# A change to a kernel

A Trainium2 kernel in Tile for eight cores. Each change is traced through the code before it is run; then its result is given, and at the end why.

## The inputs

From the reference program:

~~~python
D_MODEL = 2048
BATCH = 1
SEQ = 256
DEPTH = 1
MLSTM_HEADS = 4
MLSTM_QK_DIM = 256
MLSTM_V_DIM = 512
MLSTM_QK_WIDTH = MLSTM_HEADS * MLSTM_QK_DIM
MLSTM_WIDTH = MLSTM_HEADS * MLSTM_V_DIM
CHUNK = 64
N_GATE_COLS = 4 * MLSTM_HEADS
LRU_WIDTH = D_MODEL
LRU_BLOCKS = 16
LRU_BLOCK_DIM = LRU_WIDTH // LRU_BLOCKS
LRU_C = 8.0
CONV_W = 4
CONV_LEFT = 2
N_DIR = 2
NORM_EPS = 1e-6
N_IN = 2 * MLSTM_QK_WIDTH + 3 * MLSTM_WIDTH + N_GATE_COLS + 2 * LRU_WIDTH + 2 * D_MODEL
kernel_name = "hybrid_mlstm_rglru_gated_parallel_encoder"
_drawn_inputs = setup_float32
def setup_float32(seed: int = 0) -> dict:
    key = jax.random.key(0)
    ks = jax.random.split(key, 16)
    f32 = jnp.float32
    nrm = lambda k, shape, scale: jax.random.normal(k, shape, f32) * scale
    x = jax.random.normal(ks[0], (BATCH, SEQ, D_MODEL), f32)
    norm_g = 1.0 + nrm(ks[1], (DEPTH, D_MODEL), 0.02)
    w_in = nrm(ks[2], (DEPTH, D_MODEL, N_IN), D_MODEL ** -0.5)
    i_bias = nrm(ks[3], (DEPTH, 2 * MLSTM_HEADS), 0.1)
    f_bias = 3.0 + 3.0 * jax.random.uniform(ks[4], (DEPTH, 2 * MLSTM_HEADS), f32)
    b_if = jnp.concatenate([i_bias, f_bias], axis=-1)
    head_g = 1.0 + nrm(ks[5], (DEPTH, MLSTM_WIDTH), 0.02)
    conv_w = nrm(ks[6], (DEPTH, CONV_W, LRU_WIDTH), CONV_W ** -0.5)
    conv_b = nrm(ks[7], (DEPTH, LRU_WIDTH), 0.02)
    w_rg = nrm(ks[8], (DEPTH, N_DIR, 2, LRU_BLOCKS, LRU_BLOCK_DIM, LRU_BLOCK_DIM), LRU_BLOCK_DIM ** -0.5)
    b_rg = nrm(ks[9], (DEPTH, N_DIR, 2, LRU_WIDTH), 0.02)
    u = jax.random.uniform(ks[10], (DEPTH, N_DIR, LRU_WIDTH), f32, 0.9, 0.999)
    lru_lambda = jnp.log(u) - jnp.log1p(-u)
    w_branch_a = nrm(ks[11], (DEPTH, MLSTM_WIDTH, D_MODEL), MLSTM_WIDTH ** -0.5)
    w_branch_b = nrm(ks[12], (DEPTH, LRU_WIDTH, D_MODEL), LRU_WIDTH ** -0.5)
    w_out = nrm(ks[13], (DEPTH, D_MODEL, D_MODEL), D_MODEL ** -0.5)
    final_g = 1.0 + nrm(ks[14], (D_MODEL,), 0.02)
    return {"x": x, "norm_g": norm_g, "w_in": w_in, "b_if": b_if, "head_g": head_g,
            "conv_w": conv_w, "conv_b": conv_b, "w_rg": w_rg, "b_rg": b_rg,
            "lru_lambda": lru_lambda, "w_branch_a": w_branch_a, "w_branch_b": w_branch_b,
            "w_out": w_out, "final_g": final_g}
def setup_float32(seed=0):
    import zlib
    import numpy as np
    out = dict(_drawn_inputs(seed))
    spreads = {}
    factors = {'norm_g': 4.261, 'head_g': 8.0, 'b_rg': 8.0, 'final_g': 2.783}
    for name, (base, spread) in spreads.items():
        noise = np.random.default_rng([zlib.crc32(name.encode()), seed]).standard_normal(out[name].shape)
        drawn = base * np.exp(spread * noise) if base else spread * noise
        out[name] = __import__('jax').numpy.asarray(drawn.astype(out[name].dtype))
    for name, factor in factors.items():
        out[name] = (out[name] * factor).astype(out[name].dtype)
    return out
def setup_inputs():
    return {k: jnp.asarray(v).astype(jnp.bfloat16) for k, v in setup_float32(0).items()}
~~~

## The kernel

This version passes the check below.

~~~python
import concourse.bass as bass
from concourse import mybir
from concourse.kernels.custom_comms.operand import DstId, remote_transfer
from concourse.libnrt import (
    PhysicalAddress,
    get_dma_mask_from_physical,
    logical_to_physical_core_id,
)
GROUPS = [list(range(8))]
RANK = ("core_a", "core_b", "hbm")
BF = mybir.dt.bfloat16
F32 = mybir.dt.float32
F32R = mybir.dt.float32r
ALU = mybir.AluOpType
ACT = mybir.ActivationFunctionType
P = 128
EPS = 1e-6
NEG = -1e30
DEPTH = 3
def input_shard_spec():
    return {
        "head_g": (None, RANK),
        "conv_w": (None, None, RANK),
        "conv_b": (None, RANK),
        "w_rg": (None, None, None, RANK, None, None),
        "b_rg": (None, None, None, RANK),
        "lru_lambda": (None, None, RANK),
        "w_branch_a": (None, None, RANK),
        "w_branch_b": (None, None, RANK),
        "w_out": (None, None, RANK),
        "final_g": (RANK,),
    }
def _phys(arm):
    return [
        logical_to_physical_core_id(q, arm.node_id_4 & 1, trn_type="TRN2")
        for q in range(128)
    ]
def _to(arm, rank, mask, sem, src, dst):
    lg = arm.logical % 128
    pd = _phys(arm)[lg - lg % 8 + rank]
    reach = get_dma_mask_from_physical(arm.pa.phys, pd)
    mask = mask & reach
    assert mask, (lg, rank)
    pa = PhysicalAddress.from_phys(pd)
    return remote_transfer(
        dst_ids=[DstId(rid=pa.rid, pnc=pa.pnc)],
        dma_engine_mask=mask,
        remote_sem=sem.sem,
        src=src,
        dst=dst,
    )
def kernel(tc, ins, outs):
    nc = tc.nc
    out = outs[0]
    POOL = mybir.EngineType.Pool
    with (
        tc.sbuf_pool(name="sb", bufs=1) as sb,
        tc.sbuf_pool(name="wp", bufs=1) as wp,
        tc.psum_pool(name="pj", bufs=3) as pj,
        tc.psum_pool(name="tp", bufs=2) as tp,
        tc.psum_pool(name="ms", bufs=3) as ms,
    ):
        def T(shape, dt, name):
            return sb.tile(shape, dt, name=name)
        qk = T([P, 2, 2, 256], F32R, "qk")
        ssr = T([P, 2], F32, "ssr")
        Ya = T([P, 8, 512], BF, "Ya")
        Yb = T([P, 8, 512], BF, "Yb")
        Mg = [T([P, 8, P], BF, f"Mg{i}") for i in range(4)]
        Rt = [T([P, 8, 256], BF, f"Rt{t}") for t in range(2)]
        Rs = [T([P, 8, 2 + t], F32, f"Rs{t}") for t in range(2)]
        with tc.collective(
            replica_groups=GROUPS,
            shared_outs=[t[:] for t in [qk, ssr, Ya, Yb] + Mg + Rt + Rs],
            sems=12,
        ) as cc, tc.manual_schedule():
            _body(tc, nc, ins, out, cc, T, wp, pj, tp, ms, qk, ssr, Ya, Yb, Mg, Rt, Rs, POOL)
def _body(tc, nc, ins, out, cc, T, wp, pj, tp, ms, qk, ssr, Ya, Yb, Mg, Rt, Rs, POOL):
    early = tc.sbuf_pool(name="early", bufs=1)
    eb = early.__enter__()
    def E(shape, dt, name):
        return eb.tile(shape, dt, name=name)
    V, S, G, PE = nc.vector, nc.scalar, nc.gpsimd, nc.tensor
    AX = mybir.AxisListType
    sems = cc.sems
    x = ins["x"][0].rearrange("(t p) d -> p t d", p=P)
    win = ins["w_in"][0].rearrange("(k p) n -> p k n", p=P)
    xt = E([P, 2, 2048], BF, "xt")
    def xload(eng, c0, c1):
        eng.dma_start(out=xt[:, :, c0:c1], in_=x[:, :, c0:c1])
    ng = E([16, P], BF, "ng")
    nc.scalar.dma_start(out=ng[:], in_=ins["norm_g"][0].rearrange("(k p) -> k p", p=P))
    xload(nc.sync, 0, 256)
    xload(nc.sync, 256, 512)
    xload(nc.sync, 512, 1024)
    xload(nc.scalar, 1024, 1536)
    pid = nc.sync.partition_id()
    wt_ = E([P, P], BF, "wt_")
    V.memset(wt_[:], 1.0)
    pidv = nc.vector.partition_id()
    pidg = nc.gpsimd.partition_id()
    wps = pj.tile([P, P], F32, name="p")
    def warmup(n):
        for _ in range(n):
            PE.matmul(wps[:], lhsT=wt_[:], rhs=wt_[:], start=True, stop=True)
    vr = T([24, P], BF, "vr")
    r2 = lambda ap: ap.rearrange("(b p) -> b p", p=P)
    loads = []
    def load(dst, src, after=None):
        i = nc.sync.dma_start(out=dst, in_=src)
        for dep in ([loads[-DEPTH if len(loads) > 17 else -DEPTH - 1]] if len(loads) >= DEPTH + 1 else []) + ([after] if after else []):
            tc.add_manual_dep(
                i.ins, dep.ins.name,
                mybir.DependencyInfo(mybir.DependencyClass.Sync, mybir.DependencyReason.DATA),
                reason="bounded number of loads in flight, behind exchanges that are due")
        loads.append(i)
        return i
    wsl = [wp.tile([P, 16, 256], BF, name=f"w{i}") for i in range(6)]
    def whalf(slot, view, h, after=None):
        load(wsl[slot][:, h * 8:h * 8 + 8], view[:, h * 8:h * 8 + 8], after)
    def wload(slot, view, after=None):
        whalf(slot, view, 0, after)
        whalf(slot, view, 1)
        return wsl[slot]
    def cols(base):
        return win[:, :, bass.ds(pid * 256 + base, 256)]
    def rows(name):
        return ins[name][0].rearrange("(k p) n -> p k n", p=P)
    wxb = wsl[1]
    for q in range(4):
        if q == 2:
            xload(nc.sync, 1536, 2048)
        load(wxb[:, q * 4:q * 4 + 4], cols(8208)[:, q * 4:q * 4 + 4])
    wzb = wsl[3]
    for q in range(4):
        load(wzb[:, q * 4:q * 4 + 4], cols(10256)[:, q * 4:q * 4 + 4])
    wv = E([P, 16, 272], BF, "wv")
    load(wv[:, :, 256:272], win[:, :, 8192:8208])
    for q in range(4):
        load(wv[:, q * 4:q * 4 + 4, 0:256], cols(2048)[:, q * 4:q * 4 + 4])
    wqk = wsl[2]
    vqk = win[:, :, bass.ds((pid % 2) * 1024 + (pid // 2) * 256, 256)]
    for q in range(4):
        load(wqk[:, q * 4:q * 4 + 4], vqk[:, q * 4:q * 4 + 4])
    wrg = T([P, 2, 2, 2, P], BF, "wrg")
    for d in range(2):
        load(wrg[:, d], ins["w_rg"][0, d].rearrange("g b c e -> c g b e"))
    wo = wload(4, cols(4096))
    wz = wload(5, cols(6144))
    idb = T([P, P], BF, "idb")
    idf = T([P, P], F32, "idf")
    zf = T([P, P], F32, "zf")
    ones_b = T([P, P], BF, "ones_b")
    up = T([P, P], BF, "up")
    lo = T([P, P], BF, "lo")
    mkF = T([P, 256], F32, "mkF")
    mkB = T([P, 256], F32, "mkB")
    quart = T([P, 1], F32, "quart")
    mhalf = T([P, 2], F32, "mhalf")
    sq = T([P, 3, 2], F32, "sq")
    warm = T([P, 1], F32, "warm")
    G.memset(ones_b[:], 1.0)
    G.memset(quart[:], 0.25 + 2.0 ** -25)
    G.memset(mhalf[:], -0.5)
    G.memset(sq[:], 0.0)
    S.activation(warm[:], quart[:], ACT.Softplus)
    G.affine_select(out=idb[:], in_=ones_b[:], pattern=[[-1, P]], compare_op=ALU.is_equal,
                    fill=0.0, base=0, channel_multiplier=1)
    G.dma_start(out=vr[20:24], in_=ins["lru_lambda"][0].rearrange("d (b p) -> (d b) p", p=P))
    G.dma_start(out=vr[2:10], in_=ins["conv_w"][0].rearrange("t (b p) -> (t b) p", p=P))
    G.dma_start(out=vr[10:12], in_=r2(ins["conv_b"][0]))
    G.dma_start(out=vr[12:20], in_=ins["b_rg"][0].rearrange("d g (b p) -> (d g b) p", p=P))
    G.dma_start(out=vr[0:2], in_=r2(ins["head_g"][0]))
    bif = T([P, 16], BF, "bif")
    G.dma_start(out=bif[:], in_=ins["b_if"][0].partition_broadcast(P))
    fg = T([P, 256], BF, "fg")
    G.dma_start(out=fg[:], in_=ins["final_g"][:].partition_broadcast(P))
    G.tensor_copy(idf[:], idb[:])
    id2 = T([P, P], BF, "id2")
    G.tensor_tensor(out=id2[:], in0=idb[:], in1=idb[:], op=ALU.add)
    G.affine_select(out=up[:], in_=ones_b[:], pattern=[[1, P]], compare_op=ALU.is_ge,
                    fill=0.0, base=0, channel_multiplier=-1)
    G.affine_select(out=lo[:], in_=ones_b[:], pattern=[[-1, P]], compare_op=ALU.is_ge,
                    fill=0.0, base=0, channel_multiplier=1)
    xpad = T([P, 2, 260], F32, "xpad")
    G.memset(xpad[:], 0.0)
    warmup(16)
    gp = ms.tile([P, 64], BF, name="m")
    PE.transpose(gp[:, 0:16], ng[:], idb[:16, :16])
    gcol = T([P, 16], F32, "gcol")
    V.tensor_copy(gcol[:], gp[:, 0:16])
    hT = T([P, 16, 256], BF, "hT")
    hR = E([P, 16, 256], F32R, "hR")
    junk = [E([P, 1024], BF, f"junk{i}") for i in range(2)]
    pts = [tp.tile([P, 4, 256], BF, name="t") if i < 2 else ms.tile([P, 4, 256], BF, name="m") for i in range(4)]
    def transposes(k4):
        for kk in range(4):
            c = (k4 * 4 + kk) * P
            for t in range(2):
                PE.transpose(pts[k4][:, kk, t * P:(t + 1) * P], xt[:, t, c:c + P], idb[:])
    def evacs(dst, k4, k0=0, k1=4, on_act=None):
        for kk in range(k0, k1):
            k = k4 * 4 + kk
            if k4 % 2 if on_act is None else on_act:
                S.activation(dst[:, k, :], pts[k4][:, kk, :], ACT.Copy, scale=gcol[:, k:k + 1])
            else:
                V.tensor_scalar(dst[:, k, :], pts[k4][:, kk, :], gcol[:, k:k + 1], None, op0=ALU.mult)
    def sumsq_s(t, h, c0, c1):
        S.activation(junk[0][:, 0:c1 - c0], xt[:, t, c0:c1], ACT.Square, accum_out=sq[:, h, t:t + 1])
    def sumsq_v(t, h, c0, c1):
        xv = xt[:, t, c0:c1]
        V.scalar_tensor_tensor(out=junk[1][:, 0:c1 - c0], in0=xv, scalar=1.0, in1=xv,
                               op0=ALU.mult, op1=ALU.mult, accum_out=sq[:, h, t:t + 1])
    pxb = [pj.tile([P, 256], F32, name="p") for _ in range(2)]
    def xbmm(k0, k1):
        for c in range(2):
            for k in range(k0, k1):
                PE.matmul(pxb[c][:], lhsT=wxb[:, k, c * P:(c + 1) * P], rhs=hT[:, k, :],
                          start=(k == 0), stop=(k == 15))
    for k4 in range(3):
        transposes(k4)
    evacs(hT, 0)
    evacs(hT, 1)
    sumsq_v(1, 0, 0, 1024)
    evacs(hT, 2)
    xbmm(0, 4)
    xbmm(4, 8)
    transposes(3)
    sumsq_s(0, 0, 0, 1024)
    evacs(hT, 3, on_act=False)
    xbmm(8, 12)
    PE.transpose(gp[:, 32:56], vr[:], idb[:24, :24])
    xbmm(12, 16)
    sumsq_s(1, 1, 1024, 2048)
    sumsq_s(0, 1, 1024, 1536)
    sumsq_v(0, 2, 1536, 2048)
    rst = T([P, 2], F32, "rst")
    V.tensor_reduce(out=rst[:], in_=sq[:].rearrange("p h t -> p t h"), axis=AX.X, op=ALU.add)
    V.tensor_scalar(rst[:], rst[:], 1.0 / 2048, EPS, op0=ALU.mult, op1=ALU.add)
    vec = T([P, 24], F32, "vec")
    V.tensor_copy(vec[:], gp[:, 32:56])
    lam = vec[:, 20:24]
    brh = T([P, 8], F32, "brh")
    V.tensor_scalar(brh[:], vec[:, 12:20], 0.5, None, op0=ALU.mult)
    hg4 = T([P, 2], F32, "hg4")
    V.tensor_scalar(hg4[:], vec[:, 0:2], 0.25, None, op0=ALU.mult)
    rstd = T([P, 2], F32, "rstd")
    G.tensor_tensor(out=rstd[:], in0=rst[:], in1=mhalf[:], op=ALU.pow)
    G.memset(zf[:], 0.0)
    G.memset(mkF[:], 0.0)
    G.memset(mkB[:], 0.0)
    G.affine_select(out=mkF[:, P:], in_=zf[:], pattern=[[-1, P]], compare_op=ALU.is_ge,
                    fill=NEG, base=0, channel_multiplier=1)
    G.affine_select(out=mkB[:, :P], in_=zf[:], pattern=[[1, P]], compare_op=ALU.is_ge,
                    fill=NEG, base=0, channel_multiplier=-1)
    class Proj:
        def __init__(self, w, rhs=hT):
            self.ps = pj.tile([P, 2, 256], F32, name="p")
            self.w, self.rhs = w, rhs
        def mm(self, c, k0=0, k1=16):
            for k in range(k0, k1):
                PE.matmul(self.ps[:, c, :], lhsT=self.w[:, k, c * P:(c + 1) * P], rhs=self.rhs[:, k, :],
                          start=(k == 0), stop=(k == 15))
    pzb = Proj(wzb)
    pzb.mm(0, 0, 8)
    rp = ms.tile([P, 256], F32, name="m")
    for t in range(2):
        PE.transpose(rp[:, t * P:(t + 1) * P], rstd[:, t:t + 1].to_broadcast([P, P]), idf[:])
    pzb.mm(0, 8, 16)
    pzb.mm(1)
    evacs(hR, 1)
    evacs(hR, 3, 0, 2)
    rrow = T([P, 256], F32, "rrow")
    V.tensor_copy(rrow[:], rp[:])
    rrow2 = rrow[:].unsqueeze(1).to_broadcast([P, 2, 256])
    for b in range(2):
        V.tensor_tensor(out=xpad[:, b, 2:258], in0=pxb[b][:], in1=rrow[:], op=ALU.mult)
    vg = [pj.tile([P, 272], F32, name="p") for _ in range(2)]
    for t in range(2):
        for k in range(16):
            PE.matmul(vg[t][:], lhsT=hT[:, k, t * P:(t + 1) * P], rhs=wv[:, k, :],
                      start=(k == 0), stop=(k == 15))
    xc = T([P, 2, 256], BF, "xc")
    acc = [T([P, 2, 256], F32, f"acc{i}") for i in range(2)]
    cw = lambda t, b: vec[:, 2 + 2 * t + b:3 + 2 * t + b]
    for b in range(2):
        S.activation(acc[0][:, b], xpad[:, b, 0:256], ACT.Identity, scale=cw(0, b),
                     bias=vec[:, 10 + b:11 + b])
    le = T([P, 4], F32, "le")
    S.activation(le[:], lam, ACT.Softplus, scale=-1.0)
    evacs(hR, 3, 2, 4)
    evacs(hR, 0)
    for b in range(2):
        V.scalar_tensor_tensor(out=acc[1][:, b], in0=xpad[:, b, 1:257], scalar=cw(1, b),
                               in1=acc[0][:, b], op0=ALU.mult, op1=ALU.add)
    for b in range(2):
        V.scalar_tensor_tensor(out=acc[0][:, b], in0=xpad[:, b, 2:258], scalar=cw(2, b),
                               in1=acc[1][:, b], op0=ALU.mult, op1=ALU.add)
    for b in range(2):
        V.scalar_tensor_tensor(out=xc[:, b], in0=xpad[:, b, 3:259], scalar=cw(3, b),
                               in1=acc[0][:, b], op0=ALU.mult, op1=ALU.add)
    hc = T([P, 4], F32, "hc")
    V.tensor_scalar(hc[:], le[:], -4.0, None, op0=ALU.mult)
    xo = T([P, 2, 256], BF, "xo")
    G.tensor_copy(xo[:], xt[:, :, bass.ds(pidg * 256, 256)])
    fl = lambda t_: t_[:].rearrange("p c s -> p (c s)")
    def evac(ps, name):
        e = T([P, 2, 256], BF, name)
        V.tensor_tensor(out=e[:], in0=ps[:], in1=rrow2, op=ALU.mult)
        return e
    def tanh_half(e, name):
        t_ = T([P, 2, 256], BF, name)
        S.activation(t_[:], e[:], ACT.Tanh, scale=0.5)
        return t_
    zb = evac(pzb.ps, "zb")
    evacs(hR, 2)
    vb = [T([P, 256], BF, f"vb{t}") for t in range(2)]
    S.activation(vb[0][:], vg[0][:, 0:256], ACT.Copy, scale=rstd[:, 0:1])
    wR = E([P, 16, 256], F32R, "wR")
    G.tensor_copy(wR[:, 0:4, :], wqk[:, 0:4, :])
    S.copy(wR[:, 4:8, :], wqk[:, 4:8, :])
    G.tensor_copy(wR[:, 8:12, :], wqk[:, 8:12, :])
    S.copy(wR[:, 12:16, :], wqk[:, 12:16, :])
    gt = T([P, 2, 4], F32, "gt")
    for t in range(2):
        V.scalar_tensor_tensor(out=gt[:, t, :], in0=vg[t][:, bass.ds(pidv // 2 + 256, 4, step=4)],
                               scalar=rstd[:, t:t + 1], in1=bif[:, bass.ds(pidv // 2, 4, step=4)],
                               op0=ALU.mult, op1=ALU.add)
    ig, fgt = gt[:, :, 0:2], gt[:, :, 2:4]
    fe = T([P, 2, 2], F32, "fe")
    S.activation(fe[:], fgt, ACT.Softplus, scale=-1.0)
    S.activation(vb[1][:], vg[1][:, 0:256], ACT.Copy, scale=rstd[:, 1:2])
    lfs = T([P, 3, 2, 2], BF, "lfs")
    lr = T([P, 2, 2], F32, "lr")
    V.tensor_copy(lfs[:, 0], fe[:])
    V.tensor_tensor(out=lr[:], in0=fe[:], in1=lfs[:, 0], op=ALU.subtract)
    V.tensor_copy(lfs[:, 1], lr[:])
    V.tensor_tensor(out=lfs[:, 2], in0=lr[:], in1=lfs[:, 1], op=ALU.subtract)
    th = T([P, 2, 2, 512], F32, "th")
    a = T([P, 2, 512], F32, "a")
    def gates(g):
        for d in range(2):
            gp2 = ms.tile([P, 2, 256], F32, name="m")
            for b in range(2):
                PE.matmul(gp2[:, b, :], lhsT=wrg[:, d, g, b, :], rhs=xc[:, b, :], start=True, stop=True)
            for b in range(2):
                S.activation(th[:, d, g, b * 256:(b + 1) * 256], gp2[:, b, :], ACT.Tanh,
                             scale=0.5, bias=brh[:, d * 4 + g * 2 + b:d * 4 + g * 2 + b + 1])
    tzb = tanh_half(zb, "tzb")
    pqk = Proj(wR, hR)
    pqk.mm(0)
    gates(0)
    bp = ms.tile([P, 2, 2, 3], F32, name="m")
    part = lambda t, d: lfs[:, :, t, d]
    PE.matmul(bp[:, 0, 0, :], lhsT=up[:], rhs=part(0, 0), start=True, stop=True)
    PE.matmul(bp[:, 1, 0, :], lhsT=up[:], rhs=part(1, 0), start=True, stop=False)
    PE.matmul(bp[:, 1, 0, :], lhsT=ones_b[:], rhs=part(0, 0), start=False, stop=True)
    PE.matmul(bp[:, 1, 1, :], lhsT=lo[:], rhs=part(1, 1), start=True, stop=True)
    PE.matmul(bp[:, 0, 1, :], lhsT=lo[:], rhs=part(0, 1), start=True, stop=False)
    PE.matmul(bp[:, 0, 1, :], lhsT=ones_b[:], rhs=part(1, 1), start=False, stop=True)
    bc = T([P, 2, 2], F32, "bc")
    V.tensor_reduce(out=bc[:], in_=bp[:], axis=AX.X, op=ALU.add)
    ac = T([P, 2, 2], F32, "ac")
    V.tensor_tensor(out=ac[:], in0=ig, in1=bc[:], op=ALU.add)
    pqk.mm(1, 0, 4)
    ap_ = ms.tile([P, 2, 256], F32, name="m")
    for d in range(2):
        for t in range(2):
            PE.transpose(ap_[:, d, t * P:(t + 1) * P],
                         ac[:, t, d:d + 1].to_broadcast([P, P]), idf[:])
    for d in range(2):
        for b in range(2):
            sl = slice(b * 256, (b + 1) * 256)
            h_ = hc[:, d * 2 + b:d * 2 + b + 1]
            S.activation(a[:, d, sl], th[:, d, 0, sl], ACT.Exp, scale=h_, bias=h_)
    pqk.mm(1, 4, 16)
    am = T([P, 4, 256], F32, "am")
    wt = gm = am
    mrow = T([P, 4], F32, "mrow")
    nm = T([P, 4], F32, "nm")
    den = T([P, 4], F32, "den")
    blocks = [
        (0, 0, 0, slice(0, P), mkF[:, P:]),
        (1, 0, 1, slice(0, 256), mkF[:]),
        (2, 1, 0, slice(0, 256), mkB[:]),
        (3, 1, 1, slice(P, 256), mkB[:, :P]),
    ]
    for i, d, j, r, mk in blocks:
        V.tensor_tensor(out=am[:, i, r], in0=ap_[:, d, r], in1=mk, op=ALU.add)
    mqk = T([P, 2, 256], F32R, "mqk")
    imqk = V.tensor_tensor(out=mqk[:], in0=pqk.ps[:], in1=rrow2, op=ALU.mult)
    for i, d, j, r, mk in blocks:
        V.tensor_reduce(out=mrow[:, i:i + 1], in_=am[:, i, r], axis=AX.X, op=ALU.max)
    V.tensor_scalar(mrow[:], mrow[:], 0.0, None, op0=ALU.max)
    V.tensor_scalar(nm[:], mrow[:], -1.0, None, op0=ALU.mult)
    bd = bc[:].rearrange("p t d -> p d t")
    em = T([P, 4], F32, "em")
    V.tensor_tensor(out=em[:].rearrange("p (d t) -> p d t", d=2),
                    in0=bd, in1=mrow[:].rearrange("p (d t) -> p d t", d=2), op=ALU.subtract)
    early.__exit__(None, None, None)
    late = tc.sbuf_pool(name="late", bufs=1)
    lb = late.__enter__()
    def L(shape, dt, name):
        return lb.tile(shape, dt, name=name)
    for arm in tc.SwitchCoreId([POOL], n=256):
        r = arm.logical % 8
        cc.remote_dma_fused([
            _to(arm, r, 0x00FF, sems[0], mqk[:], qk[:, r & 1]),
            _to(arm, r ^ 1, 0xFF00, sems[0], mqk[:], qk[:, r & 1]),
        ])
    cc.wait_inc(sems[0], 16, acquire=[qk[:]])
    wga = wload(1, cols(12304), after=imqk)
    wgb = wload(0, cols(14352))
    wbb = wsl[2]
    whalf(2, rows("w_branch_b"), 0)
    for i, d, j, r, mk in blocks:
        S.activation(wt[:, i, r], am[:, i, r], ACT.Exp, bias=nm[:, i:i + 1])
    S.activation(em[:], em[:], ACT.Exp)
    a2 = T([P, 2, 512], F32, "a2")
    for d in range(2):
        V.scalar_tensor_tensor(out=a2[:, d], in0=a[:, d], scalar=1.0, in1=a[:, d],
                               op0=ALU.min, op1=ALU.mult)
    gates(1)
    gzb = L([P, 512], BF, "gzb")
    V.scalar_tensor_tensor(out=gzb[:], in0=fl(tzb), scalar=1.0, in1=fl(zb), op0=ALU.add, op1=ALU.mult)
    S.activation(a2[:, 0], a2[:, 0], ACT.Sqrt, bias=quart[:], scale=-0.25)
    u = T([P, 2, 512], F32, "u")
    xcf = xc[:].rearrange("p b s -> p (b s)")
    po = Proj(wo)
    po.mm(0)
    po.mm(1, 0, 7)
    sp = ms.tile([P, 2, 256], F32, name="m")
    for j in range(2):
        for dt in range(2):
            PE.matmul(sp[:, j, :], lhsT=qk[:, 0, dt, j * P:(j + 1) * P], rhs=qk[:, 1, dt, :],
                      start=(dt == 0), stop=(dt == 1))
    po.mm(1, 7, 16)
    for i, d, j, r, mk in blocks:
        V.scalar_tensor_tensor(out=gm[:, i, r], in0=sp[:, j, r], scalar=1.0 / 16, in1=wt[:, i, r],
                               op0=ALU.mult, op1=ALU.mult, accum_out=den[:, i:i + 1])
    V.scalar_tensor_tensor(out=nm[:], in0=den[:], scalar=-1.0, in1=den[:], op0=ALU.mult, op1=ALU.max)
    V.tensor_tensor(out=nm[:], in0=nm[:], in1=em[:], op=ALU.max)
    rd = T([P, 4], F32, "rd")
    V.reciprocal(rd[:], nm[:])
    pm = L([P, 2, 256], BF, "pm")
    V.tensor_scalar(pm[:, 0, :], gm[:, 2, :], rd[:, 2:3], None, op0=ALU.mult)
    V.tensor_scalar(pm[:, 1, :], gm[:, 1, :], rd[:, 1:2], None, op0=ALU.mult)
    V.scalar_tensor_tensor(out=pm[:, 0, :P], in0=gm[:, 0, :P], scalar=rd[:, 0:1], in1=pm[:, 0, :P],
                           op0=ALU.mult, op1=ALU.add)
    V.scalar_tensor_tensor(out=pm[:, 1, P:], in0=gm[:, 3, P:], scalar=rd[:, 3:4], in1=pm[:, 1, P:],
                           op0=ALU.mult, op1=ALU.add)
    pz = Proj(wz)
    pz.mm(0, 0, 14)
    ptp = tp.tile([P, 2, 256], BF, name="t")
    for s in range(2):
        for j in range(2):
            PE.transpose(ptp[:, s, j * P:(j + 1) * P], pm[:, j, s * P:(s + 1) * P], idb[:])
    pT = L([P, 2, 256], BF, "pT")
    S.copy(pT[:], ptp[:])
    pz.mm(0, 14, 16)
    pz.mm(1, 0, 4)
    hp = ms.tile([P, 2, 256], F32, name="m")
    for c in range(2):
        for s in range(2):
            PE.matmul(hp[:, c, :], lhsT=vb[s][:, c * P:(c + 1) * P], rhs=pT[:, s, :],
                      start=(s == 0), stop=(s == 1))
    hsq = L([P, 2, 256], BF, "hsq")
    S.activation(hsq[:], hp[:], ACT.Square)
    S.activation(a2[:, 1], a2[:, 1], ACT.Sqrt, bias=quart[:], scale=-0.25)
    hl = T([P, 2, 512], F32, "hl")
    def scan_in(d):
        V.scalar_tensor_tensor(out=u[:, d], in0=th[:, d, 1], scalar=1.0, in1=xcf, op0=ALU.add, op1=ALU.mult)
        V.tensor_tensor(out=u[:, d], in0=u[:, d], in1=a2[:, d], op=ALU.mult)
    def scan(d):
        for b in range(2):
            sl = slice(b * 256, (b + 1) * 256)
            rev = slice(None, None, -1 if d else 1)
            V.tensor_tensor_scan(out=hl[:, d, sl][:, rev], data0=a[:, d, sl][:, rev],
                                 data1=u[:, d, sl][:, rev], initial=0.0, op0=ALU.mult, op1=ALU.add)
    scan_in(0)
    scan(0)
    o = evac(po.ps, "o")
    to = tanh_half(o, "to")
    pz.mm(1, 4, 12)
    sp2 = ms.tile([P, 2], F32, name="m")
    for j in range(2):
        for c in range(2):
            PE.matmul(sp2[:, j:j + 1], lhsT=hsq[:, c, j * P:(j + 1) * P], rhs=ones_b[:, 0:1],
                      start=(c == 0), stop=(c == 1))
    pz.mm(1, 12, 16)
    ssl = T([P, 2], F32, "ssl")
    issl = V.tensor_copy(ssl[:], sp2[:])
    for arm in tc.SwitchCoreId([POOL], n=256):
        r = arm.logical % 8
        cc.remote_dma_fused([_to(arm, r ^ 1, 0xFFFF, sems[1], ssl[:], ssr[:])])
    cc.wait_inc(sems[1], 16, acquire=[ssr[:]])
    whalf(2, rows("w_branch_b"), 1, after=issl)
    whalf(3, rows("w_branch_a"), 0)
    scan_in(1)
    hn = T([P, 2], F32, "hn")
    V.tensor_tensor(out=hn[:], in0=ssl[:], in1=ssr[:], op=ALU.add)
    V.tensor_scalar(hn[:], hn[:], 1.0 / 512, EPS, op0=ALU.mult, op1=ALU.add)
    hr = T([P, 2], F32, "hr")
    G.tensor_tensor(out=hr[:], in0=hn[:], in1=mhalf[:], op=ALU.pow)
    scan(1)
    hb = T([P, 512], F32, "hb")
    V.tensor_tensor(out=hb[:], in0=hl[:, 0], in1=hl[:, 1], op=ALU.add)
    yb = L([P, 512], BF, "yb")
    iyb = V.scalar_tensor_tensor(out=yb[:], in0=hb[:], scalar=0.5, in1=gzb[:], op0=ALU.mult, op1=ALU.mult)
    inc = cc.remote_dma_broadcast_einops(Yb[:], yb[:], remote_sem=sems[2], repeat="R p f -> S p R f")
    cc.wait_inc(sems[2], inc, acquire=[Yb[:]])
    wba = wsl[3]
    whalf(3, rows("w_branch_a"), 1, after=iyb)
    z = evac(pz.ps, "z")
    tz = tanh_half(z, "tz")
    pga = Proj(wga)
    pga.mm(0)
    pga.mm(1, 0, 8)
    hrp = ms.tile([P, 256], F32, name="m")
    for t in range(2):
        PE.transpose(hrp[:, t * P:(t + 1) * P], hr[:, t:t + 1].to_broadcast([P, P]), idf[:])
    pga.mm(1, 8, 16)
    hrr = L([P, 256], F32, "hrr")
    S.copy(hrr[:], hrp[:])
    ga = evac(pga.ps, "ga")
    tga = tanh_half(ga, "tga")
    gz = L([P, 512], F32, "gz")
    V.scalar_tensor_tensor(out=gz[:], in0=fl(tz), scalar=1.0, in1=fl(z), op0=ALU.add, op1=ALU.mult)
    V.scalar_tensor_tensor(out=gz[:], in0=fl(to), scalar=1.0, in1=gz[:], op0=ALU.add, op1=ALU.mult)
    hs = L([P, 2, 256], F32, "hs")
    ya = L([P, 512], BF, "ya")
    for c in range(2):
        V.scalar_tensor_tensor(out=hs[:, c], in0=hp[:, c], scalar=hg4[:, c:c + 1], in1=hrr[:],
                               op0=ALU.mult, op1=ALU.mult)
    iya = V.tensor_tensor(out=ya[:], in0=fl(hs), in1=gz[:], op=ALU.mult)
    inc = cc.remote_dma_broadcast_einops(Ya[:], ya[:], remote_sem=sems[3], repeat="R p f -> S p R f")
    cc.wait_inc(sems[3], inc, acquire=[Ya[:]])
    pgb = Proj(wgb)
    pgb.mm(0)
    pgb.mm(1)
    gb = evac(pgb.ps, "gb")
    tgb = tanh_half(gb, "tgb")
    wout = wload(4, rows("w_out"), after=iya)
    warm2 = T([P, 1], F32, "warm2")
    S.activation(warm2[:], quart[:], ACT.Sqrt)
    epsc = T([P, 1], F32, "epsc")
    G.memset(epsc[:], EPS)
    def branch(ps, w, Y, c, t):
        for k in range(16):
            PE.matmul(ps, lhsT=w[:, k, c * P:(c + 1) * P],
                      rhs=Y[:, k // 2, (k % 2) * 256 + t * P:(k % 2) * 256 + (t + 1) * P],
                      start=(k == 0), stop=(k == 15))
    def gated(dst, g, ps):
        V.scalar_tensor_tensor(out=dst, in0=g, scalar=1.0, in1=ps, op0=ALU.add, op1=ALU.mult)
    m2 = [L([P, 2, P], F32, f"m2{t}") for t in range(2)]
    for t in range(2):
        psb = pj.tile([P, 2, P], F32, name="p")
        for c in range(2):
            branch(psb[:, c, :], wbb, Yb, c, t)
        gated(m2[t][:], tgb[:, :, t * P:(t + 1) * P], psb[:])
    for t in range(2):
        for c in range(2):
            i = t * 2 + c
            psa = pj.tile([P, P], F32, name="p")
            branch(psa[:], wba, Ya, c, t)
            m1 = L([P, P], F32, f"m1{i}")
            gated(m1[:], tga[:, c, t * P:(t + 1) * P], psa[:])
            m = L([P, P], BF, f"mm{i}")
            V.tensor_tensor(out=m[:], in0=m1[:], in1=m2[t][:, c], op=ALU.add)
            inc = cc.remote_dma_broadcast_einops(Mg[i][:], m[:], remote_sem=sems[4 + i], repeat="R p f -> S p R f")
            cc.wait_inc(sems[4 + i], inc, acquire=[Mg[i][:]])
    span = {(0, 0): (0, P), (0, 1): (P, 256), (1, 0): (0, P), (1, 1): (P, 192), (1, 2): (192, 256)}
    last = {0: 1, 1: 2}
    op = {}
    for (t, h), (f0, f1) in span.items():
        pool, nm_ = ((pj, "p"), (pj, "p"), (tp, "t"), (tp, "t"), (ms, "m"))[len(op)]
        op[t, h] = pool.tile([P, f1 - f0], F32, name=nm_)
        fs_ = slice(f0, f1)
        if t == 1:
            PE.matmul(op[t, h][:], lhsT=id2[:], rhs=xo[:, t, fs_], start=True, stop=False)
        for c in range(2):
            for r in range(8):
                PE.matmul(op[t, h][:], lhsT=Mg[2 * t + c][:, r, :], rhs=wout[:, r * 2 + c, fs_],
                          start=(t == 0 and c == 0 and r == 0), stop=(c == 1 and r == 7))
    yss = [T([P, 2 + t], F32, f"yss{t}") for t in range(2)]
    of = out[0].rearrange("(t p) (r f) -> t p r f", p=P, f=256)
    frs = []
    pat = "R p f -> S p R f"
    yx = {}
    def residual(t, h):
        f0, f1 = span[t, h]
        yx[t, h] = L([P, f1 - f0], F32, f"yx{t}{h}")
        V.scalar_tensor_tensor(out=yx[t, h][:], in0=op[t, h][:], scalar=0.5, in1=xo[:, t, f0:f1],
                               op0=ALU.mult, op1=ALU.add)
    def scaled(t, h):
        f0, f1 = span[t, h]
        fs_ = slice(f0, f1)
        sd = L([P, f1 - f0], BF, f"sd{t}{h}")
        if t == 0:
            V.tensor_tensor(out=sd[:], in0=yx[t, h][:], in1=fg[:, fs_], op=ALU.mult)
        else:
            V.scalar_tensor_tensor(out=sd[:], in0=op[t, h][:], scalar=0.5, in1=fg[:, fs_],
                                   op0=ALU.mult, op1=ALU.mult)
        inc = cc.remote_dma_broadcast_einops(Rt[t][:, :, fs_], sd[:], remote_sem=sems[8 + t], repeat=pat)
        if h == last[t]:
            cc.wait_inc(sems[8 + t], len([p for p in span if p[0] == t]) * inc, acquire=[Rt[t][:]])
    def square(t, h):
        f0, f1 = span[t, h]
        jk = L([P, f1 - f0], BF, f"jk{t}{h}")
        src, sc = (yx[t, h], 1.0) if t == 0 else (op[t, h], 0.5)
        S.activation(jk[:], src[:], ACT.Square, scale=sc, accum_out=yss[t][:, h:h + 1])
    def send_ss(t):
        inc = cc.remote_dma_broadcast_einops(Rs[t][:], yss[t][:], remote_sem=sems[10 + t], repeat=pat)
        cc.wait_inc(sems[10 + t], inc, acquire=[Rs[t][:]])
    def rms_sum(t):
        fs = T([P, 1], F32, f"fs{t}")
        V.tensor_reduce(out=fs[:], in_=Rs[t][:], axis=AX.XY, op=ALU.add)
        return fs
    def rms_root(t, fs):
        S.activation(fs[:], fs[:], ACT.Sqrt, scale=1.0 / 2048, bias=epsc[:])
    def rms_scale(t, fs):
        fr = T([P, 1], F32, f"fr{t}")
        V.reciprocal(fr[:], fs[:])
        frs.append(fr)
    fo = [L([P, 8, 256], BF, f"fo{t}") for t in range(2)]
    def store(t, r0, r1, eng=nc.sync):
        V.tensor_scalar(fo[t][:, r0:r1], Rt[t][:, r0:r1], frs[t][:], None, op0=ALU.mult)
        eng.dma_start(out=of[t][:, r0:r1], in_=fo[t][:, r0:r1])
    residual(0, 0)
    scaled(0, 0)
    square(0, 0)
    residual(0, 1)
    square(0, 1)
    send_ss(0)
    scaled(0, 1)
    scaled(1, 0)
    square(1, 0)
    fs0 = rms_sum(0)
    rms_root(0, fs0)
    scaled(1, 1)
    square(1, 1)
    rms_scale(0, fs0)
    store(0, 0, 2)
    square(1, 2)
    send_ss(1)
    scaled(1, 2)
    store(0, 2, 4)
    store(0, 4, 8)
    fs1 = rms_sum(1)
    rms_root(1, fs1)
    rms_scale(1, fs1)
    store(1, 0, 2)
    store(1, 2, 4, nc.scalar)
    store(1, 4, 8)
    late.__exit__(None, None, None)
~~~

## The check

Each version is built for the chip and then run in the instruction-level simulator with its race detector on. The run must end, and the outputs must be finite and agree with the reference within bounds. A version can fail by a data race, a semaphore race, a deadlock, NaN or inf, wrong values, a read of memory that it has not written, or a refusal by the build. The simulator fills memory that was never written with NaN and refuses most reads of bytes that still belong to an earlier tile. Tile gives a tile its slot at its first write; tiles of one tag take their slots in the order in which the code first writes them, while other ready work may be reordered; a deadlock over slots is found when the kernel is built.

## Change 1, to the kernel above

~~~diff
--- before.py
+++ after.py
@@ -89,16 +89,15 @@
     def xload(eng, c0, c1):
         eng.dma_start(out=xt[:, :, c0:c1], in_=x[:, :, c0:c1])
     ng = E([16, P], BF, "ng")
-    nc.scalar.dma_start(out=ng[:], in_=ins["norm_g"][0].rearrange("(k p) -> k p", p=P))
     xload(nc.sync, 0, 256)
-    xload(nc.sync, 256, 512)
+    xload(nc.scalar, 256, 512)
     xload(nc.sync, 512, 1024)
     xload(nc.scalar, 1024, 1536)
+    nc.sync.dma_start(out=ng[:], in_=ins["norm_g"][0].rearrange("(k p) -> k p", p=P))
     pid = nc.sync.partition_id()
     wt_ = E([P, P], BF, "wt_")
     V.memset(wt_[:], 1.0)
     pidv = nc.vector.partition_id()
-    pidg = nc.gpsimd.partition_id()
     wps = pj.tile([P, P], F32, name="p")
     def warmup(n):
         for _ in range(n):
@@ -130,7 +129,11 @@
     for q in range(4):
         if q == 2:
             xload(nc.sync, 1536, 2048)
-        load(wxb[:, q * 4:q * 4 + 4], cols(8208)[:, q * 4:q * 4 + 4])
+        if q < 2:
+            load(wxb[:, q * 4:q * 4 + 4], cols(8208)[:, q * 4:q * 4 + 4])
+        else:
+            nc.sync.dma_start(out=wxb[:, q * 4:q * 4 + 2], in_=cols(8208)[:, q * 4:q * 4 + 2])
+            load(wxb[:, q * 4 + 2:q * 4 + 4], cols(8208)[:, q * 4 + 2:q * 4 + 4])
     wzb = wsl[3]
     for q in range(4):
         load(wzb[:, q * 4:q * 4 + 4], cols(10256)[:, q * 4:q * 4 + 4])
@@ -160,12 +163,13 @@
     sq = T([P, 3, 2], F32, "sq")
     warm = T([P, 1], F32, "warm")
     G.memset(ones_b[:], 1.0)
+    G.affine_select(out=idb[:], in_=ones_b[:], pattern=[[-1, P]], compare_op=ALU.is_equal,
+                    fill=0.0, base=0, channel_multiplier=1)
     G.memset(quart[:], 0.25 + 2.0 ** -25)
     G.memset(mhalf[:], -0.5)
     G.memset(sq[:], 0.0)
     S.activation(warm[:], quart[:], ACT.Softplus)
-    G.affine_select(out=idb[:], in_=ones_b[:], pattern=[[-1, P]], compare_op=ALU.is_equal,
-                    fill=0.0, base=0, channel_multiplier=1)
+    pidg = nc.gpsimd.partition_id()
     G.dma_start(out=vr[20:24], in_=ins["lru_lambda"][0].rearrange("d (b p) -> (d b) p", p=P))
     G.dma_start(out=vr[2:10], in_=ins["conv_w"][0].rearrange("t (b p) -> (t b) p", p=P))
     G.dma_start(out=vr[10:12], in_=r2(ins["conv_b"][0]))
@@ -184,11 +188,9 @@
                     fill=0.0, base=0, channel_multiplier=1)
     xpad = T([P, 2, 260], F32, "xpad")
     G.memset(xpad[:], 0.0)
-    warmup(16)
+    warmup(17)
     gp = ms.tile([P, 64], BF, name="m")
-    PE.transpose(gp[:, 0:16], ng[:], idb[:16, :16])
     gcol = T([P, 16], F32, "gcol")
-    V.tensor_copy(gcol[:], gp[:, 0:16])
     hT = T([P, 16, 256], BF, "hT")
     hR = E([P, 16, 256], F32R, "hR")
     junk = [E([P, 1024], BF, f"junk{i}") for i in range(2)]
@@ -217,22 +219,26 @@
             for k in range(k0, k1):
                 PE.matmul(pxb[c][:], lhsT=wxb[:, k, c * P:(c + 1) * P], rhs=hT[:, k, :],
                           start=(k == 0), stop=(k == 15))
-    for k4 in range(3):
-        transposes(k4)
+    transposes(0)
+    PE.transpose(gp[:, 0:16], ng[:], idb[:16, :16])
+    V.tensor_copy(gcol[:], gp[:, 0:16])
+    transposes(1)
+    transposes(2)
     evacs(hT, 0)
     evacs(hT, 1)
-    sumsq_v(1, 0, 0, 1024)
     evacs(hT, 2)
     xbmm(0, 4)
     xbmm(4, 8)
     transposes(3)
     sumsq_s(0, 0, 0, 1024)
     evacs(hT, 3, on_act=False)
-    xbmm(8, 12)
-    PE.transpose(gp[:, 32:56], vr[:], idb[:24, :24])
-    xbmm(12, 16)
+    xbmm(8, 10)
+    xbmm(10, 12)
+    xbmm(12, 14)
+    xbmm(14, 16)
     sumsq_s(1, 1, 1024, 2048)
     sumsq_s(0, 1, 1024, 1536)
+    sumsq_v(1, 0, 0, 1024)
     sumsq_v(0, 2, 1536, 2048)
     rst = T([P, 2], F32, "rst")
     V.tensor_reduce(out=rst[:], in_=sq[:].rearrange("p h t -> p t h"), axis=AX.X, op=ALU.add)
@@ -262,6 +268,7 @@
                 PE.matmul(self.ps[:, c, :], lhsT=self.w[:, k, c * P:(c + 1) * P], rhs=self.rhs[:, k, :],
                           start=(k == 0), stop=(k == 15))
     pzb = Proj(wzb)
+    PE.transpose(gp[:, 32:56], vr[:], idb[:24, :24])
     pzb.mm(0, 0, 8)
     rp = ms.tile([P, 256], F32, name="m")
     for t in range(2):
~~~

### Trace

1. Hunks in order.
 - The `ng` load moves from the scalar queue to sync, behind the x loads. `xload(256, 512)` moves to scalar. `pidg` is read later.
 - For q = 2 and 3, `wxb` is loaded as two 2-row DMAs, the first not in `loads`.
 - The `idb` select is issued ahead of three memsets, and `pidg` after `warm`.
 - `warmup(16)` becomes 17. The `gp[:, 0:16]` transpose and `gcol` copy leave that place.
 - They return after `transposes(0)`. `sumsq_v(1, 0, ...)` moves down, and `xbmm(8, 12)` and `xbmm(12, 16)` are each split in two.
 - `PE.transpose(gp[:, 32:56], vr[:], ...)` is removed from between the xbmm calls.
 - It reappears after `pzb = Proj(wzb)`.

2. x loads. Columns 0:256, 512:1024 and 1536:2048 are on sync; 256:512 and 1024:1536 are on scalar. The union is 0:2048 with no overlap. Each region has one writer, and the transposes that read `xt` are tracked readers issued later. Complete.

3. `ng`. Is it written before `PE.transpose(gp[:, 0:16], ng[:], ...)`? The sync DMA precedes that read in program order, so Tile attaches the wait. Sync and scalar completing in any order changes nothing.

4. `wxb` pieces. q = 0 covers rows 0:4, q = 1 rows 4:8, q = 2 rows 8:10 and 10:12, q = 3 rows 12:14 and 14:16. All 16 rows are written. `loads` still gains one entry per q, so the index `loads[-DEPTH - 1]` and the threshold 17 act at the same loads as before. The two uncounted DMAs only raise the number in flight; each has its own tracked access for the matmul to depend on.

5. GpSimd order. `idb` reads `ones_b`, whose memset stands directly above. `warm` reads `quart`, still set before it. `pidg` is used first in `G.tensor_copy(xo[:], xt[:, :, bass.ds(pidg * 256, 256)])`, far below its new definition. No name is used early.

6. `gcol`. Its first reader is `evacs(hT, 0)`, after `transposes(1)` and `transposes(2)`. The order is now transposes(0), the gp transpose, copy to `gcol`, then evacs. The source columns 0:16 are written by the line just above the copy. This holds.

7. Slots of tag "m", three bufs. The first writes are gp, then pts[2] in `transposes(2)`, then pts[3] in `transposes(3)`. Previously also gp, pts[2], pts[3]. The fourth is `rp`, taking gp's slot. gp's last access is now the moved transpose on PE, which is issued before the `rp` transposes. Could this lock up? The moved transpose needs `vr`, `idb` and the earlier V reads of gp, none of which needs `rp`. There is no cycle.

8. Sums of squares. The writes are s(0,0) to sq[:,0,0], s(1,1) to sq[:,1,1], s(0,1) to sq[:,1,0], v(1,0) to sq[:,0,1] and v(0,2) to sq[:,2,0]. sq[:,2,1] stays at the memset zero. Row half t = 1 covers 0:1024 plus 1024:2048; t = 0 covers 0:1024, 1024:1536 and 1536:2048. All precede `V.tensor_reduce(out=rst[:], ...)`. junk[1] is used twice by V, in order. Right.

9. xbmm splits. The k ranges 8:10, 10:12, 12:14 and 14:16 keep `start` only at k = 0 and `stop` at k = 15. pxb[0] and pxb[1] are separate tiles, and each tile of `pj` is padded to a bank, so the extra alternation between them clears nothing of the other's.

10. The moved transpose of `vr`. Who writes `gp[:, 32:56]` before its first reader? The reader is `V.tensor_copy(vec[:], gp[:, 32:56])`, which stands after the `rst` lines and was not moved by any hunk. Next come `brh`, `hg4`, `rstd`, the mask selects, `class Proj`, `pzb = Proj(wzb)`, and only then the transpose. Program order is now read first, write second. Tile derives dependencies from traced access order, so it gives the transpose a write-after-read wait on the copy, not the copy a wait on the transpose. So nothing swaps the pair.

11. What does the copy find? Before it, gp has had one write, columns 0:16. Columns 32:56 are bytes 128:224 per partition of that bank. gp is the first tile of tag "m", so no earlier tile stored there, and no other instruction writes those columns. `warmup` writes `wps`, a `pj` tile. The 24 columns were never written; the simulator holds NaN there. The transpose that comes later fills gp, but nothing reads it again.

12. Consequences, if the run continued: `lam`, `brh`, `hg4`, the conv taps `cw` and the conv bias would all be NaN, reaching `acc`, `xc`, `th`, `a` and the outputs. The first event is the read itself.

13. Could a race come first? The copy and the moved transpose touch the same bank from V and PE, but the tracked write-after-read orders them. The copy follows the `gp[:, 0:16]` transpose and the `gcol` copy. No unordered pair is found.

14. Weighing: every other hunk closes. The one fault is certain on any schedule: `vec` is copied from `gp[:, 32:56]` before its only writer. It should be met as a read of never-written PSUM; NaN spreading onward is the next effect of the same fault, so E is the nearest alternative label.

Verdict before the run: it reads memory that it has not written, or goes out of bounds (chance of passing: 2 in 100).

### Result

The version read memory that it had not written, or went out of bounds.

~~~text
concourse.bass_interp.WorkerFailure: Worker process crashed during simulation: 1 (exit code 1), 2 (exit code 1), 3 (exit code 1), 4 (exit code 1), 5 (exit code 1), 6 (exit code 1), 7 (exit code 1), 8 (exit code 1)
Worker 1 raised RuntimeError: Attempt to read data for psum tensor m_231 (id: 2) accessed memory that's uninitialized
(The other workers' errors are in this exception's `raised`, and on stderr.)
~~~

## Why change 1 failed

Another version passed the same check. Against the failing version:

~~~diff
--- before.py
+++ after.py
@@ -240,6 +240,7 @@
     sumsq_s(0, 1, 1024, 1536)
     sumsq_v(1, 0, 0, 1024)
     sumsq_v(0, 2, 1536, 2048)
+    PE.transpose(gp[:, 32:56], vr[:], idb[:24, :24])
     rst = T([P, 2], F32, "rst")
     V.tensor_reduce(out=rst[:], in_=sq[:].rearrange("p h t -> p t h"), axis=AX.X, op=ALU.add)
     V.tensor_scalar(rst[:], rst[:], 1.0 / 2048, EPS, op0=ALU.mult, op1=ALU.add)
@@ -268,7 +269,6 @@
                 PE.matmul(self.ps[:, c, :], lhsT=self.w[:, k, c * P:(c + 1) * P], rhs=self.rhs[:, k, :],
                           start=(k == 0), stop=(k == 15))
     pzb = Proj(wzb)
-    PE.transpose(gp[:, 32:56], vr[:], idb[:24, :24])
     pzb.mm(0, 0, 8)
     rp = ms.tile([P, 256], F32, name="m")
     for t in range(2):
~~~

The rule comes from the code: in straight code, a reader gets what an instruction writes to a tile's bytes only if that instruction is traced before the reader, because Tile builds its waits from traced accesses. In the failing version `V.tensor_copy(vec[:], gp[:, 32:56])` stands before `pzb = Proj(wzb)`, and `PE.transpose(gp[:, 32:56], vr[:], idb[:24, :24])` stands after it. The copy gets no dependency on that transpose; instead the transpose waits for the copy. The only earlier write to `gp` covers columns 0:16, so columns 32:56 were never written. The message reports an uninitialized read of psum tensor `m_231`, likely `gp`, whose name is "m"; it names no instruction. The original kernel was protected by the same transpose placed between `xbmm(8, 12)` and `xbmm(12, 16)`, ahead of the copy.

The repair adds the transpose before `V.tensor_reduce(out=rst[:], ...)` and deletes the late one. That restores write before read and cures the fault.

A chip would be harmed too (not run). The Trainium skill's PSUM page says nothing resets PSUM data within a process, and that the first kernel in a fresh process reads 0.0 everywhere, so the copy would take leftovers or zeros. They would become `lam`, the gate biases, the head gain and the conv taps, and wrong values would come out.

The trace in hindsight. Step 10 decided it, by setting the unmoved copy against the moved transpose; step 11 showed that nothing else fills those columns. One step is false. Step 11 says columns 32:56 are "bytes 128:224 per partition"; `gp` is `ms.tile([P, 64], BF)`, 2 bytes an element, so they are bytes 64:112. The conclusion does not depend on it, since columns 0:16 are bytes 0:32. The result settles that the read itself stops the run, before any NaN in an output. The passing version keeps every other edit of the change, which supports the closures in steps 2 to 6, 8 and 9. It does not test what step 7 says of the late transpose, because there the last access of `gp` is the copy to `vec`; that no slot cycle arises is borne out by the failing version, which was built and reached the simulation. No step rested on left-out lines.

To carry over. When a write to part of a tile is moved later in the traced code, find every reader of exactly those columns and check that each still stands after it; a write to other columns of the same tile does not cover them.
